# A change to a kernel

A Trainium2 kernel in raw Bass. Each change is traced through the code before it is run; then its result is given, and at the end why.

## The inputs

From the reference program:

~~~python
D_MODEL = 1024
BATCH = 1
SEQ = 128
DEPTH = 2
DEC_BATCH = 1
DEC_SEQ = 512
PAST_LEN = 128
GRID_W = 64
N_BRANCH = 3
BRANCH_W = D_MODEL // 2
HY_ORDER = 2
HY_WIDTH = BRANCH_W
HY_POS_BANDS = 16
HY_POS_DIM = 1 + 2 * HY_POS_BANDS
HY_FILT_HIDDEN = 64
HY_DECAY_TARGET = 1e-2
HY_FAST_DECAY = 0.3
HY_SLOW_DECAY = 1.5
NA_HEADS = 8
NA_HEAD_DIM = BRANCH_W // NA_HEADS
NA_WIN_ROWS = 8
NA_WIN_COLS = 16
DA_HEADS = 8
DA_HEAD_DIM = BRANCH_W // (2 * DA_HEADS)
DA_V_DIM = 2 * DA_HEAD_DIM
D_FF = -(-(8 * D_MODEL) // (3 * 256)) * 256
IN_W = 3 * HY_WIDTH + 3 * BRANCH_W + 3 * BRANCH_W + N_BRANCH * D_MODEL
ROPE_BASE = 10000.0
EPS = 1e-6
Q_BLOCK = 128
NEG_INF = -1e30
kernel_name = 'hybrid_diffusion_trunk_step'
~~~

The reference program's inputs, by name, type and shape:

~~~text
x_prompt: float32 [1, 128, 1024]
x_sample: float32 [1, 512, 1024]
cache_na_k: float32 [1, 2, 128, 8, 64]
cache_na_v: float32 [1, 2, 128, 8, 64]
cache_da_k: float32 [1, 2, 128, 8, 64]
cache_da_v: float32 [1, 2, 128, 8, 64]
c: float32 [1, 1024]
c_ctx: float32 [1024]
w_ada: float32 [2, 1024, 6144]
b_ada: float32 [2, 6144]
norm_mix: float32 [2, 1024]
norm_ffn: float32 [2, 1024]
w_in: float32 [2, 1024, 7680]
hy_conv_w: float32 [2, 3, 1536]
hy_conv_b: float32 [2, 1536]
hy_filt_w1: float32 [2, 33, 64]
hy_filt_b1: float32 [2, 64]
hy_filt_w2: float32 [2, 64, 64]
hy_filt_b2: float32 [2, 64]
hy_filt_w3: float32 [2, 64, 2048]
hy_filt_freq: float32 [2, 64]
hy_bias: float32 [2, 2, 512]
na_rpb: float32 [2, 8, 15, 31]
da_lambda: float32 [2, 4, 32]
da_subln: float32 [2, 64]
w_lift: float32 [2, 3, 512, 1024]
w_out: float32 [2, 1024, 1024]
w_ffn_in: float32 [2, 1024, 5632]
w_ffn_out: float32 [2, 2816, 1024]
norm_final: float32 [1024]
~~~

## The kernel

This version passes the check below. Parts that the changes do not touch are left out, as marked.

~~~python
import math
from contextlib import ExitStack
import numpy as np
import concourse.bass as bass
from concourse import mybir
F32 = mybir.dt.float32
F32R = mybir.dt.float32r
BF16 = mybir.dt.bfloat16
ALU = mybir.AluOpType
ACT = mybir.ActivationFunctionType
AX = mybir.AxisListType.X
DEPTH = 2
D = 1024
KD = D // 128
C = 128
L = 512
T = C + L
HALF = T // 2
NT = T // 128
BW = 512
KB = BW // 128
HEADS = 8
# ... lines 23 to 32 left out
DA_SCALE = 32 ** -0.5
TW = T + 2
LAT0 = C + 1
N_UHY, N_NA, N_DA, N_MERGE, N_OUT = 12, 12, 12, 36, 8
N_FIN, N_FOUT = 2 * KFH, KFH
S_UHY = 0
# ... lines 39 to 44 stand in the diff
N_ADA = 6 * KD
N_ADA1, N_ADA2 = 3 * KD, 5 * KD
ADA_SLOTS = (2, 3, 4)
LATE = [[(0, m) for m in range(N_ADA2, N_ADA)] + [(1, m) for m in range(N_ADA2)],
        [(1, m) for m in range(N_ADA2, N_ADA)]]
# ... lines 50 to 54 left out
DA_MAP = 896
P_BADA, P_NMIX, P_NFFN, P_CW, P_CB, P_HB, P_END = 0, 48, 56, 64, 100, 112, 120
R_SUB, R_LAM, R_LI, R_END = 0, 64, 192, 194
W_LA, W_LB, W_CA, W_CB, W_EPS, W_M0, W_H0, W_END = 0, 1, 2, 3, 4, 5, 9, 11
def build(nc, a):
    ctx = ExitStack()
    with ctx:
        def sem(name):
            return ctx.enter_context(nc.semaphore(name))
# ... lines 64 to 72 left out
        whi = [keep(f"whi{i}", [128, KD, 128], F32R) for i in range(2)]
        wlo = [nc.alloc_sbuf_tensor_at(f"wlo{i}", [128, KD, 128], F32R, offset=off_raw + 4096 * i) for i in range(3)]
        ident = keep("ident", [128, 128], F32)
# ... lines 76 to 88 left out
        mx = keep("mx", [128, 4], F32)
        sums = keep("sums", [128, 2, 40], F32)
        rsum = keep("rsum", [128, 2, 40], F32)
        sum2, rsum2 = (t[:, :, :].rearrange("p a n -> p (a n)") for t in (sums, rsum))
# ... lines 93 to 96 left out
        def at(name, kib, shape, dt=F32):
            size = int(np.prod(shape[1:])) * (2 if dt == BF16 else 4)
            off = base + int(round(kib * 1024))
            assert off % 4 == 0 and off + size <= nc.sbuf_usable_end, (name, off + size)
            return nc.alloc_sbuf_tensor_at(name, list(shape), dt, offset=off)
        hhi = at("hhi", 0, [128, KD, T], F32R)
        hlo = at("hlo", 20, [128, KD, T], F32R)
# ... lines 104 to 137 left out
        yhy_lo = at("yhy_lo", 40, [128, KB, T], F32R)
        zt = at("zt", 101.5, [128, NT, BW])
        yhy_hi = at("yhy_hi", 101.5, [128, KB, T], F32R)
# ... lines 141 to 147 left out
        yna_hi = at("yna_hi", 50.5, [128, KB, T], F32R)
        yna_lo = at("yna_lo", 60.5, [128, KB, T], F32R)
# ... lines 150 to 153 left out
        bexp = at("bexp", 111.5, [128, HEADS, 5, 128])
        NRPB = 7 * 31 + 48
        rpbr = at("rpbr", 131.5, [128, HEADS, NRPB])
        nap = [at(f"nap{i}", 140 + 2 * i, [128, 512]) for i in range(2)]
        napt = [at(f"napt{i}", 144 + 2 * i, [128, 4, 128]) for i in range(2)]
        daq = at("daq", 71, [128, KB, T])
        dak = at("dak", 81, [128, KB, T])
        yda_hi = at("yda_hi", 71, [128, KB, T], F32R)
# ... lines 162 to 175 stand in the diff
        macc = [at(f"macc{i}", 96 + 2.5 * i, [128, T]) for i in range(2)]
        ahi = at("ahi", 57.5, [128, KFH, T], F32R)
        alo = at("alo", 86, [128, KFH, T], F32R)
        silu = [at(f"silu{i}", 114.5 + 2.5 * i, [128, T]) for i in range(2)]
        gact = [at(f"gact{i}", 119.5 + 2.5 * i, [128, T]) for i in range(2)]
        xo = at("xo", 57.5, [128, KD, T])
# ... lines 182 to 187 stand in the diff
        def halves(ap):
            return ap.rearrange("p (h n) -> p h n", h=2)
        s_feats = sem("feats_in")
        s_decay = sem("decay_in")
# ... lines 192 to 201 left out
        w_split = sem("strip_split")
        w_used = sem("strip_used")
# ... lines 204 to 218 left out
        s_tab = sem("tables_in")
# ... lines 220 to 238 left out
        s_hld = [sem(f"spectrum_in{i}") for i in range(2)]
# ... lines 240 to 248 left out
        s_ncache = sem("na_cache_in")
# ... lines 250 to 264 left out
        s_dcache = sem("da_cache_in")
        s_lamv = sem("lambda_dots")
        s_lame = sem("lambda_exp")
        s_ds = sem("da_scores")
        s_dm = sem("da_max")
        s_dp = sem("da_probs")
        s_da = sem("da_diff")
        s_dt = sem("da_diff_turned")
        s_dpt = sem("da_pt_ready")
        s_dpv = sem("da_pv")
        s_do = sem("da_out_kept")
        s_dss = sem("da_square_sums")
        s_dsr = sem("da_root")
        s_don = sem("da_out_normed")
        s_doT = sem("da_out_turned")
# ... lines 280 to 285 stand in the diff
        s_sig = sem("gate_sigmoid")
        s_macc = sem("merged")
        s_mhi = sem("merged_hi")
        s_mg = sem("merged_done")
        s_o = sem("out_sum")
        s_x = sem("x_added")
        s_fi = sem("ffn_in_sum")
        s_silu = sem("ffn_silu")
        s_gact = sem("ffn_product")
        s_ahi = sem("ffn_hi")
        s_act = sem("ffn_act")
        s_f = sem("ffn_out_sum")
        s_xf = sem("x_ffn_added")
        s_xo = sem("y_normed")
        per = {s.num: n for n, sems in (
            (1, (s_nv, s_dv, s_lamv, s_lame, s_dss, s_dsr, s_don)), (2, (s_modr, s_ss, s_rt)),
            (4, (s_yhi, s_yhy)), (5, (s_nve, s_no, s_noT, s_nyhi, s_yna, s_dve, s_doT, s_dyhi, s_yda)),
# ... lines 303 to 311 stand in the diff
        def grid(ap):
            return ap.rearrange("p (r b c) -> p b r c", r=ROWS, b=4)
        def rows_of(ap):
            return ap.rearrange("p (r c) -> p r c", c=BLK)
# ... lines 316 to 318 left out
        def _(sp):
# ... lines 320 to 336 left out
            def strip_load(n):
                if n >= 3:
                    sp.wait_ge(w_used, n - 1)
# ... lines 340 to 354 left out
        def _(pool):
            for n in range(DEPTH * STRIPS):
                raw, hi, lo = (w[:, :, :].rearrange("p k n -> p (k n)") for w in (wraw[n % 3], whi[n % 2], wlo[n % 3]))
# ... lines 358 to 367 left out
        def _(pe):
            def tiles_of(lay, idx, work, ready=None):
                n = lay * STRIPS + idx
                wh, wl = whi[n % 2], wlo[n % 3]
                pe.wait_ge(w_split, n + 1)
                for t, (kt, hi, lo, p, start, stop, done) in enumerate(work):
                    if ready is not None:
                        pe.wait_ge(s_h, ready + kt + 1)
                    out = pair(p)
                    for m, (w, mv) in enumerate(((wh, hi), (wh, lo), (wl, hi))):
                        for h in range(2):
                            ins = pe.matmul(out[:, h, :], w[:, kt, :], mv[:, h * HALF:(h + 1) * HALF],
                                            start=start and m == 0, stop=stop and m == 2)
                            if t == m == h == 0:
                                ins.then_inc(w_used, 1)
                    if done is not None:
                        ins.then_inc(done, 1)
            def h_work(p, done):
                return [(k, hhi[:, k, :], hlo[:, k, :], p, k == 0, k == KD - 1,
                         done if k == KD - 1 else None) for k in range(KD)]
# ... lines 388 to 478 left out
            for lay in range(DEPTH):
# ... lines 480 to 488 left out
                for o in range(2):
# ... lines 490 to 523 left out
                    for c in range(KB):
                        for anti in range(2):
                            for fc in range(1, NT):
                                if fc == 4:
                                    pe.wait_ge(s_y, nth(lay, s_y, 5 * o + 5))
                                part = anti ^ (fc > 2)
# ... lines 530 to 543 left out
                def na_scores(u):
                    qb, ch = u // 4, u % 4
# ... lines 546 to 559 left out
                    for out, r in heads:
                        pe.matmul(out[:, cache] if qb else out[:, 0:128], naq[r, ch, qb * 128:qb * 128 + 128],
                                  nckT[r, ch, :] if qb else nak[r, ch, 0:C], start=True, stop=True).then_inc(s_ns, 1)
# ... lines 563 to 604 left out
                for n in range(8):
# ... lines 606 to 608 left out
                        pe.wait_ge(s_dqe, nth(lay, s_dqe, n - 3))
                    tiles_of(lay, S_DA + n, h_work((n + 3) % 4, s_dq))
                pe.wait_ge(s_dqe, nth(lay, s_dqe, 8))
                v_strips(lay, S_DA + 8, s_dv)
# ... lines 613 to 651 stand in the diff
                    hc = slice(h * 64, (h + 1) * 64)
# ... lines 653 to 669 stand in the diff
                        pe.wait_ge(s_yda, nth(lay, s_yda, qb - 1))
                    for c in range(KB):
# ... lines 672 to 694 stand in the diff
                    tiles_of(lay, S_OUT + m, [
                        (k, mghi[:, k, :], mglo[:, k, :], m % 4, k == 0, k == KD - 1,
                         s_o if k == KD - 1 else None) for k in range(KD)])
                norm_sums(2 * lay + 1)
                for f in range(2):
                    s0 = S_FFN + f * (N_FIN + N_FOUT)
                    if f:
                        pe.wait_ge(s_xf, nth(lay, s_xf, 8))
                    for j in range(KFH):
                        c = f * KFH + j
                        if c >= 2:
                            pe.wait_ge(s_gact, nth(lay, s_gact, c - 1))
# ... lines 707 to 709 left out
                    pe.wait_ge(s_act, nth(lay, s_act, (f + 1) * KFH))
# ... lines 711 to 723 left out
        def _(act):
            A = nc.scalar.activation
# ... lines 726 to 731 left out
            def norm_root(nrm):
                act.wait_ge(s_ss, nrm + 1)
                A(halves(rstd[:, :]), pair(2), ACT.Sqrt, bias=wcol[:, W_EPS:W_EPS + 1],
                  scale=1.0 / D).then_inc(s_rt, 1)
            def norm_apply(nrm, ks):
                which, shift = nrm % 2, 24 * (nrm % 2)
                for k in ks:
# ... lines 739 to 741 left out
                    for sgm, cols in enumerate((slice(0, C), slice(C, T))):
                        A(hf[k % 2][:, cols], tn[k % 2][:, cols], ACT.Identity,
                          bias=mod[:, shift + k, sgm:sgm + 1], scale=amod[:, which, k, sgm:sgm + 1])
# ... lines 745 to 766 left out
            def keep_spectrum(lay, o, n):
                kind, fc = SPECTRA[n]
                u = 2 * lay + o
                g = 12 * u + n
                first = {("A", 0): 0, ("A", 1): 2, ("alt", 0): 1, ("alt", 1): 3}.get((kind, fc), (2 if kind == "A" else 7) + fc)
                first = 12 * u + first
# ... lines 773 to 777 left out
                if kind == "alt":
# ... lines 779 to 781 left out
                    part = 2
                else:
                    part = 0 if kind == "A" else 1
# ... lines 785 to 816 left out
            for lay in range(DEPTH):
# ... lines 818 to 832 left out
                for n in range(12):
# ... lines 834 to 838 left out
                    p0, p1 = pair((n + 3) % 4)[:, 0, :], pair((n + 3) % 4)[:, 1, :]
# ... lines 840 to 843 left out
                    A(g[:, 2:4], p1[:, 64:HALF].rearrange("p (b r c) -> p b r c", b=2, c=BLK),
                      ACT.Copy).then_inc(s_uraw, 1)
                for o in range(2):
# ... lines 847 to 855 left out
                    for i in range(NT):
                        act.wait_ge(s_ztm, nth(lay, s_ztm, 5 * o + i + 1))
                        A(zt[:, i, :], PS[:, i, :], ACT.Copy).then_inc(s_zt, 1)
                    for fc in range(2, NT):
                        load_spectrum(fc)
                    for c in range(KB):
# ... lines 862 to 865 left out
                        A(ztmp[c % 2][:, 0:T + 1], uhy[:, c, 0:T + 1], ACT.Copy,
                          scale=pars[:, lay, P_HB + 4 * o + c:P_HB + 4 * o + c + 1]).then_inc(s_zb, 1)
                        if o == 1:
# ... lines 869 to 872 left out
                            A(blocks_of(yhy_hi[:, c, C:T]), grid(ztmp[c % 2][:, LAT0:LAT0 + L]), ACT.Copy).then_inc(s_yhi, 1)
                act.wait_ge(s_yhy, nth(lay, s_yhy, 4))
                act.dma_start(nckT[:, :, :], a["cache_na_k"][lay]).then_inc(s_ncache, 16)
                act.dma_start(ncv[:, :], a["cache_na_v"][lay]).then_inc(s_ncache, 16)
                act.dma_start(rpbr[:, :, :], a["rpb"][lay]).then_inc(s_ncache, 16)
                if lay == 0:
                    act.dma_start(cond[1][:, :, :], conds).then_inc(s_cond[0], 16)
                    for k in range(ADA_SLOTS[1]):
                        ada_load(1, k, (lay, N_ADA1 + k))
                def strip_hi(n):
                    if n in HI_ON_ACT:
                        act.wait_ge(w_in[n % 3], 16 * (n // 3 + 1))
                        act.wait_ge(w_used, n)
                        A(whi[n % 2][:, :, :], wraw[n % 3][:, :, :], ACT.Copy).then_inc(w_hi, 1)
                for n in range(8):
                    strip_hi(lay * STRIPS + S_NA + n + 1)
# ... lines 889 to 895 stand in the diff
                act.dma_start(a["new_na_k"][lay], nak[:, :, 0:C]).then_inc(s_ko, 16)
                for n in range(8, N_NA):
                    strip_hi(lay * STRIPS + S_NA + n + 1)
                act.wait_ge(s_nv, nth(lay, s_nv, 1))
                for i in range(NT):
                    A(nav[:, i, :], PS[:, i, :], ACT.Copy).then_inc(s_nve, 1)
                act.wait_ge(s_nve, nth(lay, s_nve, 1))
                act.dma_start(a["new_na_v"][lay], nav[:, 0, :]).then_inc(s_ko, 16)
                for n in range(40):
# ... lines 905 to 910 left out
                    A(nap[n % 2][:, 0:nk], src, ACT.Exp, bias=mx[:, n % 2:n % 2 + 1], scale=-1.0,
                      accum_out=sums[:, 0, n:n + 1]).then_inc(s_np, 1)
                act.wait_ge(s_ko, nth(lay, s_ko, 16 * 2))
                for qb in range(NT):
                    act.wait_ge(s_noT, nth(lay, s_noT, qb + 1))
                    src = PS[:, 4 + qb % 2, :]
                    A(yna_hi[:, :, qb * 128:(qb + 1) * 128], src.rearrange("p (c n) -> p c n", c=KB),
                      ACT.Copy).then_inc(s_nyhi, 1)
                act.wait_ge(s_yna, nth(lay, s_yna, 5))
                act.dma_start(dckb[:, :, :], a["cache_da_k"][lay]).then_inc(s_dcache, 16)
                act.dma_start(dcv[:, :], a["cache_da_v"][lay]).then_inc(s_dcache, 16)
                act.wait_ge(s_lamv, nth(lay, s_lamv, 1))
                A(lamt[:, 66:68], lamt[:, 64:66], ACT.Exp).then_inc(s_lame, 1)
                for n in range(8):
# ... lines 925 to 927 left out
                    A(halves(draw[n % 2][:, :]), pair((n + 3) % 4), ACT.Copy,
                      scale=-DA_SCALE if n < 4 else 1.0).then_inc(s_dqe, 1)
                act.wait_ge(s_drope, nth(lay, s_drope, 8))
                act.dma_start(a["new_da_k"][lay], dak[:, :, 0:C]).then_inc(s_ko, 16)
                act.wait_ge(s_dv, nth(lay, s_dv, 1))
                for i in range(NT):
# ... lines 934 to 985 stand in the diff
                for k in range(ADA_SLOTS[2]):
                    ada_load(2, LATE0[lay] + k, late[k])
                norm_root(2 * lay + 1)
                act.wait_ge(s_modr, nth(lay, s_modr, 2))
                norm_apply(2 * lay + 1, range(KD))
                for f in range(2):
                    for j in range(KFH):
                        c = f * KFH + j
                        act.wait_ge(s_fi, nth(lay, s_fi, c + 1))
                        if c >= 2:
                            act.wait_ge(s_gact, nth(lay, s_gact, c - 1))
                        A(halves(silu[j % 2][:, :]), pair(2 * (j % 2)), ACT.Silu).then_inc(s_silu, 1)
                        act.wait_ge(s_gact, nth(lay, s_gact, c + 1))
                        A(ahi[:, j, :], gact[j % 2][:, :], ACT.Copy).then_inc(s_ahi, 1)
# ... lines 1000 to 1009 left out
        def _(dve):
            V = nc.vector
            def add_squares(nrm, k):
                dve.wait_ge(s_sq, 8 * nrm + k + 1)
                dve.drain()
                if k == 1:
                    V.tensor_tensor(ssum[:, :], sq[0][:, :], sq[1][:, :], ALU.add).then_inc(s_ssa, 2)
                else:
                    V.tensor_tensor(ssum[:, :], ssum[:, :], sq[k % 2][:, :], ALU.add).then_inc(s_ssa, 1)
            def norm_apply(nrm):
# ... lines 1020 to 1022 left out
                def low(k):
                    dve.wait_ge(s_hi, 8 * nrm + k + 1)
                    V.tensor_tensor(hlo[:, k, :], hf[k % 2][:, :], hhi[:, k, :], ALU.subtract).then_inc(s_h, 1)
                for k in range(KD):
                    if k >= 2:
                        dve.wait_ge(s_hi, 8 * nrm + k - 1)
                    V.tensor_tensor(tn[k % 2][:, :], x[:, k, :], rstd[:, :], ALU.mult).then_inc(s_t, 1)
# ... lines 1030 to 1138 left out
            for lay in range(DEPTH):
# ... lines 1140 to 1158 left out
                for o in range(2):
# ... lines 1160 to 1171 left out
                    for c in range(KB):
# ... lines 1173 to 1177 left out
                        lo, hi = t[:, LAT0:LAT0 + 256], t[:, LAT0 + 511:LAT0 + 255:-1]
# ... lines 1179 to 1229 left out
                def na_out(qb):
# ... lines 1231 to 1233 left out
                    V.tensor_tensor(nao[:, qb, :].rearrange("p (h d) -> p h d", h=HEADS),
                                    PS[:, 6 + qb % 2, :].rearrange("p (h d) -> p h d", h=HEADS),
                                    rsum[:, 0, 8 * qb:8 * qb + 8].unsqueeze(2).broadcast_to([128, HEADS, 64]),
                                    ALU.mult).then_inc(s_no, 1)
# ... lines 1238 to 1251 left out
                dve.wait_ge(s_ko, nth(lay, s_ko, 16 * 2))
                for qb in range(NT):
                    dve.wait_ge(s_nyhi, nth(lay, s_nyhi, qb + 1))
                    cols = slice(qb * 128, (qb + 1) * 128)
                    V.tensor_tensor(yna_lo[:, :, cols], PS[:, 4 + qb % 2, :].rearrange("p (c n) -> p c n", c=KB),
                                    yna_hi[:, :, cols], ALU.subtract).then_inc(s_yna, 1)
# ... lines 1258 to 1261 left out
                V.tensor_reduce(lamt[:, 64:66], lamt[:, 0:64].rearrange("p (a d) -> p a d", a=2), AX,
                                ALU.add).then_inc(s_lamv, 1)
# ... lines 1264 to 1266 left out
                for n in range(8):
# ... lines 1268 to 1270 left out
                    V.stream_shuffle(dsw[:, :], r[:, C:T], [i ^ 1 for i in range(32)])
                    V.tensor_copy(dst[:, n % 4, 0:C], r[:, 0:C])
                    V.tensor_tensor(dst[:, n % 4, C:T], r[:, C:T], ropec[:, :], ALU.mult)
                    dve.drain()
                    V.tensor_tensor(dsw[:, :], dsw[:, :], ropes[:, :], ALU.mult)
# ... lines 1276 to 1282 stand in the diff
                    V.tensor_reduce(mx[:, q:q + 2], both[:, :, 0:keys], AX, ALU.min).then_inc(s_dm, 1)
                def da_diff(n):
                    qb, c = n // HEADS, coef[:, n % 2:n % 2 + 1]
                    dve.wait_ge(s_dp, nth(lay, s_dp, n + 1))
                    V.reciprocal(rsum2[:, 2 * n:2 * n + 2], sum2[:, 2 * n:2 * n + 2])
                    dve.drain()
                    V.scalar_tensor_tensor(c, sum2[:, 2 * n:2 * n + 1], rsum2[:, 2 * n + 1:2 * n + 2],
                                           lamt[:, 68:69], ALU.mult, ALU.mult)
                    dve.drain()
                    p1, p2 = dp1[n % 2], dp2[n % 2]
                    lo = 0 if qb else 512
                    V.scalar_tensor_tensor(p1[:, lo:640], p2[:, lo:640], c, p1[:, lo:640],
                                           ALU.mult, ALU.add).then_inc(s_da, 1)
# ... lines 1296 to 1312 stand in the diff
                dve.drain()
                V.tensor_reduce(ssq[:, :], dosq[:, :, :].rearrange("p t (h d) -> p (t h) d", h=HEADS), AX,
                                ALU.add).then_inc(s_dss, 1)
                dve.wait_ge(s_dsr, nth(lay, s_dsr, 1))
                V.reciprocal(ssq[:, :], ssq[:, :])
                V.tensor_scalar(lamt[:, 0:64], rep[:, R_SUB:R_SUB + 64], rep[:, R_LI + 1:R_LI + 2], None, ALU.mult)
                dve.drain()
                o3 = dao[:, :, :].rearrange("p t (h d) -> p (t h) d", h=HEADS)
                V.tensor_tensor(o3, o3, ssq[:, :].unsqueeze(2).broadcast_to([128, 40, 64]), ALU.mult)
# ... lines 1322 to 1327 stand in the diff
                    cols = slice(qb * 128, (qb + 1) * 128)
# ... lines 1329 to 1350 stand in the diff
                                        ALU.subtract).then_inc(s_mg, 1)
                def add_to_x(m, p, gate, done):
                    p0, p1 = PS[:, 2 * p, :], PS[:, 2 * p + 1, :]
                    for src, cols, sgm in ((p0[:, 0:C], slice(0, C), 0), (p0[:, C:HALF], slice(C, HALF), 1),
                                           (p1[:, 0:HALF], slice(HALF, T), 1)):
                        ins = V.scalar_tensor_tensor(x[:, m, cols], src, mod[:, gate + m, sgm:sgm + 1],
                                                     x[:, m, cols], ALU.mult, ALU.add)
# ... lines 1358 to 1377 left out
                for f in range(2):
                    for j in range(KFH):
                        c = f * KFH + j
                        dve.drain()
                        dve.wait_ge(s_silu, nth(lay, s_silu, c + 1))
                        V.tensor_tensor(halves(gact[j % 2][:, :]), halves(silu[j % 2][:, :]), pair(2 * (j % 2) + 1),
                                        ALU.mult).then_inc(s_gact, 1)
                        dve.wait_ge(s_ahi, nth(lay, s_ahi, c + 1))
                        V.tensor_tensor(alo[:, j, :], gact[j % 2][:, :], ahi[:, j, :],
                                        ALU.subtract).then_inc(s_act, 1)
# ... lines 1388 to 1408 left out
SPECTRA = (("A", 0), ("alt", 0), ("A", 1), ("alt", 1), ("A", 2), ("A", 3), ("A", 4),
# ... lines 1410 to 1414 left out
def _two_pi_parts():
    rest, parts = 2 * math.pi, []
    for bits in (10, 10):
        scale = 2.0 ** (bits - math.ceil(math.log2(rest)))
        part = math.floor(rest * scale) / scale
# ... lines 1420 to 1426 left out
TOKENS = np.arange(L).reshape(ROWS, 4, BLK).transpose(1, 0, 2).reshape(-1)
def constants():
# ... lines 1429 to 1442 left out
    half = np.arange(L // 2)
# ... lines 1444 to 1491 left out
def kernel(**inputs):
# ... lines 1493 to 1504 left out
    def cols(w, c0, k=KD):
        return w[:, c0:c0 + 128].reshape(k, 128, 128).transpose(1, 0, 2).reshape(128, -1)
    strips, adas = [], []
    for l in range(DEPTH):
        wi, wl, wo, wf, wg = (g[k][l] for k in ("w_in", "w_lift", "w_out", "w_ffn_in", "w_ffn_out"))
        adas += [g["w_ada"][l][:, 128 * m:128 * m + 128].T for m in range(N_ADA)]
        strips += [cols(wi, 128 * m) for m in range(12)]
        for b in (1536, 3072):
            strips += [cols(wi, b + 128 * m) for m in range(8)]
# ... lines 1514 to 1523 stand in the diff
                c0 = 128 * (f * KFH + j)
                strips += [cols(wf, c0), cols(wf, DFF + c0)]
            rows = wg[f * KFH * 128:(f + 1) * KFH * 128].reshape(KFH, 128, KD, 128)
            tiles = rows.transpose(2, 0, 1, 3).reshape(N_FOUT, KD, 128, 128)
            strips += [t.transpose(1, 0, 2).reshape(128, -1) for t in tiles]
    n["w_strips"] = np.stack(strips)
    n["w_ada"] = np.stack(adas).reshape(DEPTH, N_ADA, 128, D)
# ... lines 1531 to 1534 left out
    n["par"] = np.concatenate([np.concatenate([chunks(g[k][l]) for k in (
        "b_ada", "norm_mix", "norm_ffn", "hy_conv_w", "hy_conv_b", "hy_bias")], axis=1) for l in range(DEPTH)],
        axis=1).reshape(128, DEPTH, P_END)
# ... lines 1538 to 1570 left out
    ys = y[C:][np.argsort(TOKENS)]
    nav, dav = (np.asarray(r[f"out_{k}"]) for k in ("new_na_v", "new_da_v"))
    nak, dak = (np.asarray(r[f"out_{k}"]).transpose(0, 3, 2, 1) for k in ("new_na_k", "new_da_k"))
# ... lines 1574 to 1576 left out
~~~

## The check

Each version is built for the chip and then run in the instruction-level simulator with its race detector on. The run must end, and the outputs must be finite and agree with the reference within bounds. A version can fail by a data race, a semaphore race, a deadlock, NaN or inf, wrong values, a read of memory that it has not written, or a refusal by the build. The simulator fills memory that was never written with NaN and refuses most reads of bytes that still belong to an earlier tile.

## Change 1, to the kernel above

~~~diff
--- before.py
+++ after.py
@@ -39,6 +39,7 @@
 S_NA = S_UHY + N_UHY
 S_DA = S_NA + N_NA
 S_MERGE = S_DA + N_DA
+S_LAST = S_MERGE + 24
 S_OUT = S_MERGE + N_MERGE
 S_FFN = S_OUT + N_OUT
 STRIPS = S_FFN + 2 * (N_FIN + N_FOUT)
@@ -162,14 +163,16 @@
         yda_lo = at("yda_lo", 81, [128, KB, T], F32R)
         dav = at("dav", 91, [128, NT, BW])
         dao = at("dao", 111.5, [128, NT, BW])
-        dcv = at("dcv", 123.5, [128, BW])
-        dckb = at("dckb", 125.5, [128, KB, 512])
-        dp1 = [at(f"dp1{i}", 133.5 + 5 * i, [128, 640]) for i in range(2)]
-        dp2 = [at(f"dp2{i}", 136 + 5 * i, [128, 640]) for i in range(2)]
-        dpt = [at(f"dpt{i}", 143.5 + 2.5 * i, [128, 5, 128]) for i in range(2)]
-        dsw = at("dsw", 143.5, [128, L])
-        draw = [at(f"draw{i}", 133.5 + 2.5 * i, [128, T]) for i in range(2)]
-        dosq = at("dosq", 123.5, [128, NT, BW])
+        dcv = at("dcv", 121.5, [128, BW])
+        dckb = at("dckb", 123.5, [128, KB, 512])
+        dp1 = [at(f"dp1{i}", 131.5 + 5 * i, [128, 640]) for i in range(2)]
+        dp2 = [at(f"dp2{i}", 134 + 5 * i, [128, 640]) for i in range(2)]
+        dpt = at("dpt", 141.5, [128, 5, 128])
+        dsw = at("dsw", 141.5, [128, L])
+        draw = [at(f"draw{i}", 131.5 + 2.5 * i, [128, T]) for i in range(2)]
+        dosq = at("dosq", 131.5, [128, NT, BW])
+        hsig = [at(f"hsig{i}", 144 + 2.5 * i, [128, T]) for i in range(2)]
+        hacc = [at(f"hacc{i}", 149 + 2.5 * i, [128, T]) for i in range(2)]
         mghi = at("mghi", 111.5, [128, KD, T], F32R)
         mglo = at("mglo", 131.5, [128, KD, T], F32R)
         sig = [at(f"sig{i}", 91 + 2.5 * i, [128, T]) for i in range(2)]
@@ -182,6 +185,7 @@
         PS = ctx.enter_context(nc.psum_tensor("PS", [128, 8, 512], F32))
         PSF = PS[:, :, :].rearrange("p b n -> p (b n)")
         conds = nc.dram_tensor("conds", [128, 2, D], F32, kind="Internal").ap()
+        part = nc.dram_tensor("part", [KD, 128, T], F32, kind="Internal").ap()
         spectra = nc.dram_tensor("spectra", [DEPTH, 2, NT, 128, 3, BW], F32, kind="Internal").ap()
         def pair(p):
             return PS[:, 2 * p:2 * p + 2, 0:HALF]
@@ -280,6 +284,12 @@
         s_dyhi = sem("yda_hi_done")
         s_yda = sem("yda_done")
         s_ko = sem("cache_k_out")
+        s_hgate = sem("early_gate_sum")
+        s_hsig = sem("early_gate_sigmoid")
+        s_hlift = sem("early_lift_sum")
+        s_hlused = sem("early_lift_used")
+        s_spill = sem("early_merge_out")
+        s_back = sem("early_merge_in")
         s_lift = sem("lift_sum")
         s_lused = sem("lift_used")
         s_gate = sem("gate_sum")
@@ -303,9 +313,14 @@
             (8, (s_zeo, s_zb, s_zn, s_nq, s_nqe, s_dq, s_dqe, s_drope, s_macc, s_mhi, s_mg, s_o, s_x)),
             (10, (s_ztm, s_zt, s_z, s_y, s_inv)), (12, (s_u, s_uraw, s_uconv)),
             (16, (s_sq, s_ssa, s_t, s_hi, s_h, s_f, s_xf)),
-            (22, (s_fi, s_silu, s_gact, s_ahi, s_act)), (24, (s_lift, s_lused, s_gate, s_sig)), (32, (s_dcache,)),
+            (22, (s_fi, s_silu, s_gact, s_ahi, s_act)), (32, (s_hgate, s_hsig, s_hlift, s_hlused)), (8, (s_lift, s_lused, s_gate, s_sig)), (32, (s_dcache,)),
             (40, (s_ns, s_nm, s_np, s_nt, s_npt, s_npv, s_ds, s_dm, s_dp, s_da, s_dt, s_dpt, s_dpv, s_do)),
-            (48, (s_ncache,)), (64, (s_ko,)), (80, s_hld), (112, (s_tab,))) for s in sems}
+            (48, (s_ncache,)), (64, (s_ko,)), (80, s_hld), (112, (s_tab,)), (128, (s_spill, s_back))) for s in sems}
+        def steps_before(n):
+            return min(5 * n, 40) + max(0, (312 * (min(n, 40) - 8)) // 32)
+        def halves_in(steps):
+            g, r = divmod(steps, 48)
+            return 8 * g + (r // 8 if r < 32 else 4 + (r - 32) // 4)
         def nth(lay, s, n):
             return lay * per[s.num] + n
         block = ctx.enter_context(nc.Block())
@@ -613,39 +628,60 @@
                 pe.wait_ge(s_dcache, nth(lay, s_dcache, 32))
                 pe.wait_ge(s_drope, nth(lay, s_drope, 8))
                 pe.wait_ge(s_dve, nth(lay, s_dve, 5))
+                ys = ((yhy_hi, yhy_lo), (yna_hi, yna_lo), (yda_hi, yda_lo))
+                def merge_step(j):
+                    g, r = divmod(j, 48)
+                    lift = r >= 32
+                    m, half, k = ((r - 32) // 8, r // 4 % 2, r % 4) if lift else (r // 16, r // 8 % 2, r % 8)
+                    e = 8 * g + 4 * lift + 2 * m + half
+                    if k == 0 and e >= 3:
+                        g0, e0 = divmod(e - 3, 8)
+                        pe.wait_ge(*((s_hsig, nth(lay, s_hsig, 4 * g0 + e0 + 1)) if e0 < 4 else
+                                     (s_hlused, nth(lay, s_hlused, 4 * g0 + e0 - 3))))
+                    n = lay * STRIPS + S_MERGE + 3 * g + (2 if lift else m)
+                    first = k == half == 0 and (m == 0 or not lift)
+                    if first:
+                        pe.wait_ge(w_split, n + 1)
+                    kt = 4 * m + k if lift else k
+                    hi, lo = ys[g % 2] if lift else (hhi, hlo)
+                    cols = slice(half * HALF, (half + 1) * HALF)
+                    out = PS[:, 5 + e % 3, 0:HALF]
+                    for i, (w, mv) in enumerate(((whi[n % 2], hi), (whi[n % 2], lo), (wlo[n % 3], hi))):
+                        ins = pe.matmul(out, w[:, kt, :], mv[:, k, cols], start=(k == i == 0),
+                                        stop=(k == (3 if lift else 7) and i == 2))
+                        if first and i == 0:
+                            ins.then_inc(w_used, 1)
+                    if k == (3 if lift else 7):
+                        ins.then_inc(s_hlift if lift else s_hgate, 1)
                 def da_scores(n):
-                    qb, h, b = n // HEADS, n % HEADS, 3 * (n % 2)
+                    qb, h = n // HEADS, n % HEADS
                     ch = h // 2
                     r1, r2 = (slice(64 * (h % 2) + 32 * m, 64 * (h % 2) + 32 * m + 32) for m in range(2))
                     q1, q2 = (daq[r, ch, qb * 128:qb * 128 + 128] for r in (r1, r2))
-                    if n >= 2:
-                        pe.wait_ge(s_dp, nth(lay, s_dp, n - 1))
+                    if n >= 1:
+                        pe.wait_ge(s_dp, nth(lay, s_dp, n))
                     if qb == 0:
-                        pe.matmul(PS[:, b + 1, 0:128], q1, dak[r1, ch, 0:C], start=True, stop=True)
-                        pe.matmul(PS[:, b + 2, 384:512], q2, dak[r2, ch, 0:C], start=True, stop=True).then_inc(s_ds, 1)
+                        pe.matmul(PS[:, 1, 0:128], q1, dak[r1, ch, 0:C], start=True, stop=True)
+                        pe.matmul(PS[:, 2, 384:512], q2, dak[r2, ch, 0:C], start=True, stop=True).then_inc(s_ds, 1)
                         return
-                    pe.matmul(PS[:, b, :], q1, dak[r1, ch, C:T], start=True, stop=True)
-                    pe.matmul(PS[:, b + 2, 0:384], q2, dak[r2, ch, C + 128:T], start=True, stop=True)
-                    pe.matmul(PS[:, b + 1, 384:512], q2, dak[r2, ch, C:C + 128], start=True, stop=True)
-                def da_cache_scores(n):
-                    qb, h, b = n // HEADS, n % HEADS, 3 * (n % 2)
-                    if qb == 0:
-                        return
-                    q = daq[:, h // 2, qb * 128:qb * 128 + 128]
-                    k = dckb[:, h // 2, 256 * (h % 2):256 * (h % 2) + 256]
-                    pe.matmul(PS[:, b + 1, 0:128], q, k[:, 0:128], start=True, stop=True)
-                    pe.matmul(PS[:, b + 2, 384:512], q, k[:, 128:256], start=True, stop=True).then_inc(s_ds, 1)
+                    pe.matmul(PS[:, 0, :], q1, dak[r1, ch, C:T], start=True, stop=True)
+                    pe.matmul(PS[:, 2, 0:384], q2, dak[r2, ch, C + 128:T], start=True, stop=True)
+                    pe.matmul(PS[:, 1, 384:512], q2, dak[r2, ch, C:C + 128], start=True, stop=True)
+                    q = daq[:, ch, qb * 128:qb * 128 + 128]
+                    k = dckb[:, ch, 256 * (h % 2):256 * (h % 2) + 256]
+                    pe.matmul(PS[:, 1, 0:128], q, k[:, 0:128], start=True, stop=True)
+                    pe.matmul(PS[:, 2, 384:512], q, k[:, 128:256], start=True, stop=True).then_inc(s_ds, 1)
                 def da_turn(n):
                     pe.wait_ge(s_da, nth(lay, s_da, n + 1))
                     if n >= 1:
                         pe.wait_ge(s_dpt, nth(lay, s_dpt, n))
                     if n // HEADS:
                         for i in range(4):
-                            pe.transpose(PS[:, 6, i * 128:(i + 1) * 128], dp1[n % 2][:, i * 128:(i + 1) * 128],
+                            pe.transpose(PS[:, 3, i * 128:(i + 1) * 128], dp1[n % 2][:, i * 128:(i + 1) * 128],
                                          ident[:, :])
                     if n >= 1:
                         pe.wait_ge(s_do, nth(lay, s_do, n))
-                    pe.transpose(PS[:, 7, 0:128], dp1[n % 2][:, 512:640], ident[:, :]).then_inc(s_dt, 1)
+                    pe.transpose(PS[:, 4, 0:128], dp1[n % 2][:, 512:640], ident[:, :]).then_inc(s_dt, 1)
                 def da_pv(n):
                     qb, h = n // HEADS, n % HEADS
                     pe.wait_ge(s_dpt, nth(lay, s_dpt, n + 1))
@@ -653,17 +689,25 @@
                     vs = [(4, dav[:, 0, hc])] if qb == 0 else \
                         [(i, dav[:, 1 + i, hc]) for i in range(4)] + [(4, dcv[:, hc])]
                     for r, (i, v) in enumerate(vs):
-                        ins = pe.matmul(PS[:, 7, 128:192], dpt[n % 2][:, i, :], v,
+                        ins = pe.matmul(PS[:, 4, 128:192], dpt[:, i, :], v,
                                         start=(r == 0), stop=(r == len(vs) - 1))
                     ins.then_inc(s_dpv, 1)
-                for n in range(2):
-                    da_scores(n)
-                for n in range(40):
-                    da_turn(n)
-                    if n + 2 < 40:
-                        da_scores(n + 2)
-                        da_cache_scores(n + 2)
-                    da_pv(n)
+                for n in range(41):
+                    j0, more = steps_before(n), steps_before(n + 1) - steps_before(n)
+                    if n < 40:
+                        da_scores(n)
+                    for j in range(j0, j0 + more // 3):
+                        merge_step(j)
+                    if n:
+                        da_turn(n - 1)
+                    for j in range(j0 + more // 3, j0 + 2 * more // 3):
+                        merge_step(j)
+                    if n:
+                        da_pv(n - 1)
+                    for j in range(j0 + 2 * more // 3, j0 + more):
+                        merge_step(j)
+                for j in range(steps_before(40), 384):
+                    merge_step(j)
                 pe.wait_ge(s_don, nth(lay, s_don, 1))
                 for qb in range(NT):
                     if qb >= 2:
@@ -672,23 +716,23 @@
                         ins = pe.transpose(PS[:, qb % 2, c * 128:(c + 1) * 128],
                                            dao[:, qb, c * 128:(c + 1) * 128], ident[:, :])
                     ins.then_inc(s_doT, 1)
-                pe.wait_ge(s_yda, nth(lay, s_yda, 5))
-                ys = ((yhy_hi, yhy_lo), (yna_hi, yna_lo), (yda_hi, yda_lo))
+                pe.wait_ge(s_hsig, nth(lay, s_hsig, 32))
+                pe.wait_ge(s_hlused, nth(lay, s_hlused, 32))
                 for mp in range(4):
-                    for b in range(3):
-                        g = mp * 6 + b * 2
-                        s0 = S_MERGE + mp * 9 + b * 3
-                        for m in range(2):
-                            if g + m >= 2:
-                                pe.wait_ge(s_sig, nth(lay, s_sig, g + m - 1))
-                            tiles_of(lay, s0 + m, h_work(2 + m, s_gate))
-                        if g:
-                            pe.wait_ge(s_lused, nth(lay, s_lused, g))
-                        tiles_of(lay, s0 + 2, [
-                            (4 * m + k, ys[b][0][:, k, :], ys[b][1][:, k, :], m, k == 0, k == KB - 1,
-                             s_lift if k == KB - 1 else None) for m in range(2) for k in range(KB)])
+                    for m in range(2):
+                        g = 2 * mp + m
+                        if g >= 2:
+                            pe.wait_ge(s_sig, nth(lay, s_sig, g - 1))
+                        tiles_of(lay, S_LAST + 3 * mp + m, h_work(2 + m, s_gate))
+                    if mp == 0:
+                        pe.wait_ge(s_yda, nth(lay, s_yda, 5))
+                    else:
+                        pe.wait_ge(s_lused, nth(lay, s_lused, 2 * mp))
+                    tiles_of(lay, S_LAST + 3 * mp + 2, [
+                        (4 * m + k, yda_hi[:, k, :], yda_lo[:, k, :], m, k == 0, k == KB - 1,
+                         s_lift if k == KB - 1 else None) for m in range(2) for k in range(KB)])
                 pe.wait_ge(s_mg, nth(lay, s_mg, 8))
-                pe.wait_ge(s_sig, nth(lay, s_sig, 24))
+                pe.wait_ge(s_sig, nth(lay, s_sig, 8))
                 for m in range(KD):
                     if m >= 4:
                         pe.wait_ge(s_x, nth(lay, s_x, m - 3))
@@ -889,7 +933,7 @@
                     act.wait_ge(s_nq, nth(lay, s_nq, n + 1))
                     dst, sc = (naq, -0.125) if n < 4 else (nak, 1.0)
                     A(halves(dst[:, n % 4, :]), pair((n + 3) % 4), ACT.Copy, scale=sc).then_inc(s_nqe, 1)
-                    for k in range(2 * n + 3, min(2 * n + 5, N_ADA2 - N_ADA1)):
+                    for k in range(max(2 * n, 3), 2 * n + 2):
                         if lay == 0:
                             ada_load(1, k, (lay, N_ADA1 + k))
                 act.wait_ge(s_nqe, nth(lay, s_nqe, 8))
@@ -934,52 +978,80 @@
                     A(dav[:, i, :], PS[:, i, :], ACT.Copy).then_inc(s_dve, 1)
                 act.wait_ge(s_dve, nth(lay, s_dve, 1))
                 act.dma_start(a["new_da_v"][lay], dav[:, 0, :]).then_inc(s_ko, 16)
-                def da_exp(n):
-                    qb, b, q = n // HEADS, 3 * (n % 2), 2 * (n % 2)
-                    act.wait_ge(s_dm, nth(lay, s_dm, n + 1))
-                    if n >= 2:
-                        act.wait_ge(s_dt, nth(lay, s_dt, n - 1))
-                    lo = 0 if qb else 512
-                    p0 = 512 * b
-                    A(dp1[n % 2][:, lo:640], PSF[:, p0 + lo:p0 + 640], ACT.Exp,
-                      bias=mx[:, q:q + 1], scale=-1.0, accum_out=sum2[:, 2 * n:2 * n + 1])
-                    p0 += DA_MAP
-                    A(dp2[n % 2][:, lo:640], PSF[:, p0 + lo:p0 + 640], ACT.Exp,
-                      bias=mx[:, q + 1:q + 2], scale=-1.0,
-                      accum_out=sum2[:, 2 * n + 1:2 * n + 2]).then_inc(s_dp, 1)
+                def da_exp(n, m):
+                    lo, q = 0 if n // HEADS else 512, 2 * (n % 2) + m
+                    if m == 0:
+                        act.wait_ge(s_dm, nth(lay, s_dm, n + 1))
+                        if n >= 2:
+                            act.wait_ge(s_dt, nth(lay, s_dt, n - 1))
+                    p = (dp1, dp2)[m][n % 2]
+                    ins = A(p[:, lo:640], PSF[:, DA_MAP * m + lo:DA_MAP * m + 640], ACT.Exp,
+                            bias=mx[:, q:q + 1], scale=-1.0, accum_out=sum2[:, 2 * n + m:2 * n + m + 1])
+                    if m:
+                        ins.then_inc(s_dp, 1)
                 def da_keep(n):
-                    qb = n // HEADS
                     act.wait_ge(s_dt, nth(lay, s_dt, n + 1))
-                    if n >= 2:
-                        act.wait_ge(s_dpv, nth(lay, s_dpv, n - 1))
-                    lo = 0 if qb else 512
-                    A(dpt[n % 2][:, :, :].rearrange("p i n -> p (i n)")[:, lo:640], PSF[:, 3072 + lo:3072 + 640],
+                    if n >= 1:
+                        act.wait_ge(s_dpv, nth(lay, s_dpv, n))
+                    lo = 0 if n // HEADS else 512
+                    A(dpt[:, :, :].rearrange("p i n -> p (i n)")[:, lo:640], PSF[:, 1536 + lo:1536 + 640],
                       ACT.Copy).then_inc(s_dpt, 1)
-                da_exp(0)
-                da_exp(1)
-                for n in range(40):
-                    da_keep(n)
-                    if n + 2 < 40:
-                        da_exp(n + 2)
-                act.wait_ge(s_ko, nth(lay, s_ko, 16 * 4))
+                def early_sigmoid(e):
+                    g, r = divmod(e, 8)
+                    if r >= 4:
+                        return
+                    m, cols = r // 2, slice(r % 2 * HALF, (r % 2 + 1) * HALF)
+                    act.wait_ge(s_hgate, nth(lay, s_hgate, 4 * g + r + 1))
+                    if g:
+                        act.wait_ge(s_hlused, nth(lay, s_hlused, 4 * g + r - 3))
+                    A(hsig[m][:, cols], PS[:, 5 + e % 3, 0:HALF], ACT.Sigmoid).then_inc(s_hsig, 1)
+                    if r == 3 and g and g % 2 == 0:
+                        early_out(g // 2 - 1)
+                def early_out(mp):
+                    act.wait_ge(s_hlused, nth(lay, s_hlused, 8 * mp + 8))
+                    for m in range(2):
+                        act.dma_start(part[2 * mp + m], hacc[m][:, :]).then_inc(s_spill, 16)
+                kept = 0
+                for n in range(41):
+                    if n < 40:
+                        da_exp(n, 0)
+                    if n:
+                        da_keep(n - 1)
+                    if n < 40:
+                        da_exp(n, 1)
+                    ready = halves_in(steps_before(n) + 2 * (steps_before(n + 1) - steps_before(n)) // 3)
+                    for e in range(kept, ready):
+                        early_sigmoid(e)
+                    kept = ready
                 act.wait_ge(s_dss, nth(lay, s_dss, 1))
                 A(ssq[:, :], ssq[:, :], ACT.Sqrt, bias=wcol[:, W_EPS:W_EPS + 1],
                   scale=1.0 / 64).then_inc(s_dsr, 1)
+                for e in range(kept, 64):
+                    early_sigmoid(e)
+                act.wait_ge(s_spill, nth(lay, s_spill, 16 * 6))
+                act.wait_ge(s_dpv, nth(lay, s_dpv, 40))
+                for m in range(2):
+                    act.dma_start(macc[m][:, :], part[m]).then_inc(s_back, 16)
+                act.wait_ge(s_ko, nth(lay, s_ko, 16 * 4))
                 for qb in range(NT):
                     act.wait_ge(s_doT, nth(lay, s_doT, qb + 1))
                     A(yda_hi[:, :, qb * 128:(qb + 1) * 128], PS[:, qb % 2, :].rearrange("p (c n) -> p c n", c=KB),
                       ACT.Copy).then_inc(s_dyhi, 1)
+                early_out(3)
                 for i in range(4):
-                    for b in range(3):
-                        for m in range(2):
-                            g = i * 6 + b * 2 + m
-                            act.wait_ge(s_gate, nth(lay, s_gate, g + 1))
-                            if g >= 2:
-                                act.wait_ge(s_lused, nth(lay, s_lused, g - 1))
-                            A(halves(sig[m][:, :]), pair(2 + m), ACT.Sigmoid).then_inc(s_sig, 1)
+                    for m in range(2):
+                        g = i * 2 + m
+                        act.wait_ge(s_gate, nth(lay, s_gate, g + 1))
+                        if g >= 2:
+                            act.wait_ge(s_lused, nth(lay, s_lused, g - 1))
+                        A(halves(sig[m][:, :]), pair(2 + m), ACT.Sigmoid).then_inc(s_sig, 1)
                     for m in range(2):
                         act.wait_ge(s_macc, nth(lay, s_macc, i * 2 + m + 1))
                         A(mghi[:, 2 * i + m, :], macc[m][:, :], ACT.Copy).then_inc(s_mhi, 1)
+                    for m in range(2 * i + 2, min(2 * i + 4, KD)):
+                        act.wait_ge(s_mg, nth(lay, s_mg, m - 1))
+                        act.wait_ge(s_spill, nth(lay, s_spill, 16 * 8))
+                        act.dma_start(macc[m % 2][:, :], part[m]).then_inc(s_back, 16)
                 norm_squares(2 * lay + 1, range(KD), (s_x, nth(lay, s_x, 1)))
                 late = LATE[lay]
                 act.dma_start(cond[2][:, :, :], conds).then_inc(s_cond[1], 16)
@@ -1276,7 +1348,7 @@
                     dve.drain()
                     V.tensor_tensor(dst[:, n % 4, C:T], dst[:, n % 4, C:T], dsw[:, :], ALU.add).then_inc(s_drope, 1)
                 def da_max(n):
-                    p0, q = 3 * 512 * (n % 2) + (0 if n // HEADS else 512), 2 * (n % 2)
+                    p0, q = 0 if n // HEADS else 512, 2 * (n % 2)
                     keys = 640 if n // HEADS else 128
                     dve.wait_ge(s_ds, nth(lay, s_ds, n + 1))
                     both = PSF[:, p0:p0 + 2 * DA_MAP].rearrange("p (m n) -> p m n", m=2)
@@ -1296,17 +1368,38 @@
                 def da_out(n):
                     qb, h = n // HEADS, n % HEADS
                     dve.wait_ge(s_dpv, nth(lay, s_dpv, n + 1))
-                    V.tensor_scalar(dao[:, qb, 64 * h:64 * h + 64], PS[:, 7, 128:192],
+                    V.tensor_scalar(dao[:, qb, 64 * h:64 * h + 64], PS[:, 4, 128:192],
                                     rsum2[:, 2 * n:2 * n + 1], None, ALU.mult).then_inc(s_do, 1)
                 dve.drain()
-                da_max(0)
-                da_max(1)
-                for n in range(40):
-                    da_diff(n)
-                    if n >= 1:
-                        da_out(n - 1)
-                    if n + 2 < 40:
-                        da_max(n + 2)
+                def early_merge(e):
+                    g, r = divmod(e, 8)
+                    if r < 4:
+                        return
+                    m, cols = (r - 4) // 2, slice(r % 2 * HALF, (r % 2 + 1) * HALF)
+                    dve.wait_ge(s_hlift, nth(lay, s_hlift, 4 * g + r - 3))
+                    dve.wait_ge(s_hsig, nth(lay, s_hsig, 4 * g + r - 3))
+                    lift = PS[:, 5 + e % 3, 0:HALF]
+                    if g % 2 == 0:
+                        if g:
+                            dve.wait_ge(s_spill, nth(lay, s_spill, 16 * g))
+                        V.tensor_tensor(hacc[m][:, cols], hsig[m][:, cols], lift, ALU.mult).then_inc(s_hlused, 1)
+                    else:
+                        V.tensor_tensor(hsig[m][:, cols], hsig[m][:, cols], lift, ALU.mult)
+                        dve.drain()
+                        V.tensor_tensor(hacc[m][:, cols], hacc[m][:, cols], hsig[m][:, cols],
+                                        ALU.add).then_inc(s_hlused, 1)
+                kept = 0
+                for n in range(41):
+                    if n >= 2:
+                        da_out(n - 2)
+                    if n:
+                        da_diff(n - 1)
+                    if n < 40:
+                        da_max(n)
+                    ready = halves_in(steps_before(n) + 2 * (steps_before(n + 1) - steps_before(n)) // 3)
+                    for e in range(kept, ready):
+                        early_merge(e)
+                    kept = ready
                 da_out(39)
                 dve.drain()
                 V.tensor_tensor(dosq[:, :, :], dao[:, :, :], dao[:, :, :], ALU.mult)
@@ -1322,6 +1415,8 @@
                 dve.drain()
                 V.tensor_tensor(o3, o3, lamt[:, 0:64].unsqueeze(1).broadcast_to([128, 40, 64]),
                                 ALU.mult).then_inc(s_don, 1)
+                for e in range(kept, 64):
+                    early_merge(e)
                 dve.wait_ge(s_ko, nth(lay, s_ko, 16 * 4))
                 for qb in range(NT):
                     dve.wait_ge(s_dyhi, nth(lay, s_dyhi, qb + 1))
@@ -1329,22 +1424,15 @@
                     V.tensor_tensor(yda_lo[:, :, cols], PS[:, qb % 2, :].rearrange("p (c n) -> p c n", c=KB),
                                     yda_hi[:, :, cols], ALU.subtract).then_inc(s_yda, 1)
                 for i in range(4):
-                    for b in range(3):
-                        for m in range(2):
-                            g = i * 6 + b * 2 + m
-                            if b == 0:
-                                dve.drain()
-                            dve.wait_ge(s_lift, nth(lay, s_lift, g + 1))
-                            dve.wait_ge(s_sig, nth(lay, s_sig, g + 1))
-                            if b == 0:
-                                ins = V.tensor_tensor(halves(macc[m][:, :]), halves(sig[m][:, :]), pair(m), ALU.mult)
-                            else:
-                                V.tensor_tensor(halves(sig[m][:, :]), halves(sig[m][:, :]), pair(m), ALU.mult)
-                                dve.drain()
-                                ins = V.tensor_tensor(macc[m][:, :], macc[m][:, :], sig[m][:, :], ALU.add)
-                            ins.then_inc(s_lused, 1)
-                            if b == 2:
-                                dve.drain().then_inc(s_macc, 1)
+                    for m in range(2):
+                        g = i * 2 + m
+                        dve.wait_ge(s_lift, nth(lay, s_lift, g + 1))
+                        dve.wait_ge(s_sig, nth(lay, s_sig, g + 1))
+                        dve.wait_ge(s_back, nth(lay, s_back, 16 * (g + 1)))
+                        V.tensor_tensor(halves(sig[m][:, :]), halves(sig[m][:, :]), pair(m), ALU.mult)
+                        dve.drain()
+                        V.tensor_tensor(macc[m][:, :], macc[m][:, :], sig[m][:, :], ALU.add).then_inc(s_lused, 1)
+                        dve.drain().then_inc(s_macc, 1)
                     for m in range(2):
                         dve.wait_ge(s_mhi, nth(lay, s_mhi, i * 2 + m + 1))
                         V.tensor_tensor(mglo[:, 2 * i + m, :], macc[m][:, :], mghi[:, 2 * i + m, :],
@@ -1514,10 +1602,9 @@
             for s in range(4):
                 v = wi[256 * s:256 * s + 256, b + 1024:b + 1536].reshape(2, 128, 512)
                 strips.append(v.transpose(1, 0, 2).reshape(128, -1))
-        for mp in range(4):
-            for b in range(3):
-                strips += [cols(wi, 4608 + b * D + 128 * (2 * mp + m)) for m in range(2)]
-                strips.append(np.concatenate([cols(wl[b], 128 * (2 * mp + m), KB) for m in range(2)], axis=1))
+        for mp, b in [(mp, b) for mp in range(4) for b in range(2)] + [(mp, 2) for mp in range(4)]:
+            strips += [cols(wi, 4608 + b * D + 128 * (2 * mp + m)) for m in range(2)]
+            strips.append(np.concatenate([cols(wl[b], 128 * (2 * mp + m), KB) for m in range(2)], axis=1))
         strips += [cols(wo, 128 * m) for m in range(8)]
         for f in range(2):
             for j in range(KFH):
~~~

### Trace

1. The diff, in order.
 - `S_LAST = S_MERGE + 24` is a strip index.
 - The DA buffers move 2 KiB down, `dpt` becomes single, and `hsig`/`hacc` appear at 144 to 154 KiB.
 - DRAM `part` [8,128,640] is added.
 - Six semaphores are added, with new `per` totals and `steps_before`/`halves_in`.
 - PE: `merge_step` in banks 5-7, scores in banks 0-2, turn and PV in banks 3-4, then a last gate/lift loop for branch 2.
 - ACT: the `ada_load` range, split `da_exp`, `early_sigmoid`, `early_out`, and `macc` reloads on `s_back`.
 - DVE: `early_merge`, and a final loop waiting on `s_back`.
 - Host: strip order.

2. Strips. `(mp,b)` for b<2 gives g = 2*mp+b, three strips each, 24 in all; then the four b=2 triples start at S_LAST. `merge_step` uses `3 * g + (2 if lift else m)`. For r=0..31, m=r//16, half=r//8%2, k=r%8. For r=32..47, m=(r-32)//8, half=r//4%2, k=r%4. `first` holds once per strip, so `w_used` rises 3 per group, 24 in total, and strips are used strictly in order. The lift weight index `4 * m + k` matches the concatenation of two KB-wide blocks. This closes.

3. Name `part`: does `part = 2` in `keep_spectrum` or `part = anti ^ (fc > 2)` in PE hide the DRAM tensor? Both assign in other function scopes; `early_out` sits in the ACT function, whose printed body assigns no `part`. Closed on the printed lines.

4. Score banks. Map 1 occupies PSF 0..640, map 2 896..1536. Bank 1 [0:128] = 512..640, bank 1 [384:512] = 896..1024, bank 2 [0:384] = 1024..1408, bank 2 [384:512] = 1408..1536. All cells are covered. `da_scores(n)` waits `s_dp` n, so both exps of n-1, and the DVE max before them, are done. Turn uses bank 3 and bank 4 [0:128]; ACT reads PSF 1536..2176, the same cells. PV writes bank 4 [128:192] after `s_dpt` n+1, and the next bank 4 transpose waits `s_do` n+1. No engine pair meets in a bank.

5. Banks 5-7. Half e starts after half e-3 is consumed: a gate by `s_hsig` 4*g0+e0+1, a lift by `s_hlused` 4*g0+e0-3. For e=3 the wait is s_hsig 1; for e=7, e-3=4 gives s_hlused 1; for e=63, e-3=60 (g0=7, e0=4) gives 29. Counts match. The first writer follows `s_dqe` 8 and `s_dve` 5.

6. Deadlock over consumption? `steps_before` gives 5 per trip to n=8 and 9 or 10 after, 352 at n=40. ACT consumes at the end of trip n the halves finished by the two-thirds point P2. If a half finishes at P2+1 of trip n', ACT takes it at the end of trip n'+1, which needs `da_turn(n')`, issued after the first third of that trip. Half e starts at least 8 steps later, at P2+9, while that first third ends by P2+7. So PE has already issued the turn. DVE needs only scores and the exps of the previous trip. Tail: halves_in(352) = 56+2 = 58; the gates among halves 58..63 run on ACT after `s_dsr`, and `da_out(39)` needs none of them. No cycle.

7. `hsig` reuse: gate (g,r) waits `s_hlused` 4*g+r-3, the merge of (g-1,r). `hacc` reuse: even g waits `s_spill` 16*g. At g=2 that is 32, exactly the two DMAs so far; the next pair is issued only after `s_hlused` 16. Full totals, so one value has one meaning. The 16*6 and 16*8 waits are totals too.

8. Memory. `dp1`/`dp2` take 131.5..141.5, `dpt` 141.5..144, `hsig` 144..149, `hacc` 149..154. `dosq` 131.5..141.5 is written after `s_dpv` 40. `macc` 96..101 lies over `dav`; the reload waits `s_dpv` 40. The outgoing `dav[:, 0, :]` DMA is at 91..93, under `sig`, which follows `s_ko` 64. `mglo[7]` covers 149..151.5, the old `hacc[0]`, and is written after a reload that followed `s_spill` 128. The branch inputs `yhy` and `yna` reach PE through ACT's waits and `s_dcache`. The ends of the `at` regions in omitted lines are unseen; the top needs base + 154 KiB, which cannot be summed here.

9. The `ada_load` range: old k = 3..15 over n = 0..6; new n=1 gives 3, n=2 gives 4,5, n=7 gives 14,15. The same set, later. Its consumer is in omitted lines.

10. Reloads. ACT issues back to back `for m in range(2): act.dma_start(macc[m][:, :], part[m]).then_inc(s_back, 16)`, with no wait between them. DVE waits `dve.wait_ge(s_back, nth(lay, s_back, 16 * (g + 1)))`. For g=0 in layer 0 the threshold is 16 while both DMAs are in flight, and 32 can still arrive. Must the first 16 come from DMA 0? The Trainium skill, on why a DMA increments by 16, says each engine posts its own +1 and that two DMAs in flight sharing a semaphore can meet the earlier threshold with the later one's increments. It also says completion is not FIFO per issuing engine. So 16 may be, for instance, 10 from m=0 and 6 from m=1, with part of `macc[0]` not landed when DVE adds `sig` to it.

11. Does anything order the pair? Both follow the same `s_spill` 96 and `s_dpv` 40 waits. The `s_ko`, `s_doT` and gate waits that follow concern other transfers; none waits on `s_back`. DVE's other waits, `s_lift` and `s_sig`, give no link to these DMAs. The time elapsed before g=0 is no ordering.

12. The later pairs. After i=0, m=2 waits `s_mg` 1 and m=3 waits `s_mg` 2. Nothing waits for DMA 2 to land before DMA 3 is issued, so DVE's wait for 48 at g=2 has the same ambiguity; likewise 80 and 112. Only the even totals 32, 64, 96, 128 are unambiguous. Elsewhere, `w_in[n % 3]` and the two `s_hld` keep separate semaphores, and `s_ko` is awaited at 32 and 64.

13. The final loop otherwise: gate g waits `s_sig` g-1, lifts wait `s_lused` 2*mp, `macc[m%2]` is refilled after `s_mg` m-1, and `s_macc` comes from a drain. These close.

14. Ranking: the odd-multiple `s_back` thresholds (16, 48, 80, 112) can be met by increments of either of two unordered DMAs, on every run of the program structure. Values in a given run may still be right if the first lands first. The forecast is a semaphore race on `s_back`, first at g=0 of layer 0. The remaining doubt is whether the detector treats two DMAs of one queue as ordered.

Verdict before the run: it fails with a semaphore race (chance of passing: 29 in 100).

### Result

The version failed with a semaphore race.

~~~text
SemaphoreRace: DVE (I-24273) waits for semaphore $218 early_merge_in >= 16, which can be met by Activation (I-21026) (incremented it to 16) and also by Activation (I-21027) (incremented it to 32): on hardware the wait may pass after either.
~~~

## Trying a fix

Step 10 found it: DVE's `early_merge_in >= 16` is g=0 on `s_back`; the two Activation instructions are the `macc` reloads. Step 12 covers 48, 80 and 112. The repair must await each pair's full total before either slot is read.

~~~diff
--- before.py
+++ after.py
@@ -1429,5 +1429,5 @@
                         dve.wait_ge(s_lift, nth(lay, s_lift, g + 1))
                         dve.wait_ge(s_sig, nth(lay, s_sig, g + 1))
-                        dve.wait_ge(s_back, nth(lay, s_back, 16 * (g + 1)))
+                        dve.wait_ge(s_back, nth(lay, s_back, 32 * (i + 1)))
                         V.tensor_tensor(halves(sig[m][:, :]), halves(sig[m][:, :]), pair(m), ALU.mult)
                         dve.drain()
~~~

Both slots of pair i now wait for 32, 64, 96 or 128, so both reloads must have landed. The next pair is issued only after `s_mg` increments that DVE makes after these waits, so its increments cannot fill the count. No cycle arises: every awaited reload needs only the previous pair's `s_mg`. The layer total stays 128, and no semaphore or memory is added. A hidden fault in left-out lines, likely around the later `ada_load` calls, is the main doubt. Chance of passing: 85 in 100.

The patched version passed the check.

The pass confirms that full-pair totals remove the race and expose no second fault in the check; the patched version was not run on a chip. The patch cures the fault. It gives up overlap: the add into `macc[0]` also waits for `macc[1]`'s load. "must await each pair's full total" is too strong: one semaphore per `macc` slot would also do. "needs only the previous pair's `s_mg`" is false: reloads also wait on `s_spill`, and the first pair on `s_dpv`. The `ada_load` doubt was a guess at left-out lines.

## Why change 1 failed

The Trainium skill gives the rule: each DMA engine posts its own +1, and completion is not FIFO per issuing engine, so a threshold below the total in flight proves no particular load. A chip could be harmed: DVE could add `sig` to a partly loaded `macc[0]`. Before the change no DMA wrote `macc`; DVE built it in place from the b == 0 product, with its own drains in between.

The trace in hindsight. The forecast before the run was right. Step 10 decided it, and steps 11 and 12 found no ordering and the same fault in later pairs.

Step 1 is false at "The DA buffers move 2 KiB down": `dosq` goes from 123.5 up to 131.5, while `dav` and `dao` stay. Step 6 holds at "Half e starts at least 8 steps later": half e is the waiter on the bank of half e-3, after two halves of at least 4 steps each. It is false at "DVE needs only scores and the exps of the previous trip": in trip n DVE also runs `da_out(n - 2)`, which waits `s_dpv` n-1. PE issues that PV in trip n-1, at the two-thirds point, so before any half that finishes later in that trip. Its conclusion of no cycle still holds.

The result settles step 14's doubt: the checker does not treat the increments of these two DMAs, both issued by Activation, as ordered. In the patched version each `s_back` threshold equals the most that can have been issued before DVE passes the wait, so no later load can fill it. Steps 3, 8 and 9 leaned partly on left-out lines.

To carry over. When a change puts several DMAs on one semaphore, check at each wait whether a DMA that the wait does not count can already have been issued. The threshold can then be ambiguous, even with one issuing queue, unless that DMA was issued only after a wait for the full increments of the counted ones.
